# A change to a kernel

A Trainium2 kernel in raw Bass. Each change is traced through the code before it is run; then its result is given, and at the end why.

## The inputs

From the reference program:

~~~python
D_MODEL = 2048
BATCH = 1
SEQ = 256
DEPTH = 1
N_META = 16
BLOCK_Q = 128
D_MIX = D_MODEL
D_ATTN = D_MIX // 2
D_CONV = D_MIX - D_ATTN
ATTN_HEAD_DIM = 128
N_ATTN_HEADS = D_ATTN // ATTN_HEAD_DIM
CONV_GROUP_DIM = 128
N_CONV_GROUPS = D_CONV // CONV_GROUP_DIM
GROUP_DIM = 128
N_GROUPS = D_MIX // GROUP_DIM
CONV_WIDTH = 3
D_FF = -(-8 * D_MODEL // (3 * 256)) * 256
D_IN = 3 * D_ATTN + 3 * D_CONV + N_ATTN_HEADS
EPS = 1e-6
NEG = -1e30
GRID_W = 64
CTX_LEN = 256
MLA_HEADS = 8
MLA_NOPE = 128
MLA_ROPE = 64
MLA_V = 128
MLA_Q_RANK = 512
MLA_KV_RANK = 512
MLA_SCALE = (MLA_NOPE + MLA_ROPE) ** -0.5
ROPE_BASE = 10000.0
NA_HEADS = 4
NA_HEAD_DIM = 128
NA_KH = 8
NA_KW = 16
NA_SCALE = NA_HEAD_DIM ** -0.5
FN_GROUPS = 4
FN_CH = 128
MLA_WIDTH = MLA_HEADS * MLA_V
NA_WIDTH = NA_HEADS * NA_HEAD_DIM
FN_WIDTH = FN_GROUPS * FN_CH
MIX_WIDTH = MLA_WIDTH + NA_WIDTH + FN_WIDTH
IN_SPLITS = (MLA_Q_RANK, MLA_KV_RANK, MLA_ROPE, NA_WIDTH, NA_WIDTH, NA_WIDTH, FN_WIDTH)
def setup_inputs(seed=0):
    out = dict(first_inputs(seed))
    for name, value in second_inputs(seed + 1).items():
        if name != "x":
            out[name + "_2"] = value
    return out
def setup_inputs(seed=0):
    import zlib
    import numpy as np
    out = dict(_drawn_inputs(seed))
    spreads = {}
    factors = {'out_gain': 3.505,
     'norm_ffn': 4.808,
     'final_norm': 2.731,
     'g_attn_2': 8.0,
     'g_ffn_2': 4.315,
     'g_q_2': 8.0,
     'g_kv_2': 8.0,
     'na_rpb_2': 8.0,
     'conv_b_2': 4.97,
     'g_final_2': 2.781}
    for name, (base, spread) in spreads.items():
        noise = np.random.default_rng([zlib.crc32(name.encode()), seed]).standard_normal(out[name].shape)
        drawn = base * np.exp(spread * noise) if base else spread * noise
        out[name] = __import__('jax').numpy.asarray(drawn.astype(out[name].dtype))
    for name, factor in factors.items():
        out[name] = (out[name] * factor).astype(out[name].dtype)
    return out
~~~

## The kernel

This version passes the check below. Parts that the changes do not touch are left out, as marked.

~~~python
from contextlib import ExitStack
import numpy as np
import concourse.bass as bass
from concourse import mybir
F32 = mybir.dt.float32
F32R = mybir.dt.float32r
ALU = mybir.AluOpType
ACT = mybir.ActivationFunctionType
AX_X = mybir.AxisListType.X
P = 128
D = 2048
KT = D // P
NX = 256
NM = 16
N1 = NM + NX
HEADS = 8
# ... lines 17 to 39 left out
    def __init__(self, name, its, halves, c, tiles=2, loop=True, x_at=(), ctx_at=(), tile0=0):
        self.name, self.its, self.halves, self.c, self.tiles = name, its, halves, c, tiles
# ... lines 42 to 49 left out
    for part, its in (("a", 8), ("b", 8), ("c", 6)):
# ... lines 51 to 93 left out
for _n, _w in (("norm_mix", 16), ("out_gain", 16), ("norm_ffn", 16), ("final_norm", 16), ("g_attn", 16),
               ("g_ffn", 16), ("g_final", 16), ("g_q", 4), ("g_kv", 4),
               ("b_mod", MOD_TILES), ("conv1", 24), ("conv2_w0", 88), ("conv2_w1", 88), ("conv2_w2", 88),
               ("conv2_b", 88), ("b_f", 1), ("eps", 1), ("one", 1), ("scratch", 1)):
# ... lines 98 to 101 left out
for _n, _w in (("ident", P), ("mean", P), ("causal", 2 * N1)):
# ... lines 103 to 114 left out
def build(nc, tokens, ctx_tokens, cols_d, tables1_d, tables2_d, stream, mod_stream, c_rows, na_bias_d, w_fnet_d, out):
    stack = ExitStack()
    with stack:
        def sem(name):
            return stack.enter_context(nc.semaphore(name))
# ... lines 120 to 224 left out
        ps = stack.enter_context(nc.psum_tensor("ps", [P, 8, 512], F32))
# ... lines 226 to 229 left out
        def col(name, i=0, n=1):
            return cols[:, COLS[name][0] + i:COLS[name][0] + i + n]
# ... lines 232 to 235 left out
        ident, mean = tab("ident"), tab("mean")
# ... lines 237 to 254 left out
        gm_done = sem("gm_done")
        sq_ready, sq_added = sem("sq_ready"), sem("sq_added")
        mix_hi, mix_lo, mix_row, k_scaled = sem("mix_hi"), sem("mix_lo"), sem("mix_row"), sem("k_scaled")
        stat_ready, std_ready, inv_ready, rstd_ready = sem("stat_ready"), sem("std_ready"), sem("inv_ready"), sem("rstd_ready")
        sum_sq, sum_added, tile0_done = sem("sum_sq"), sem("sum_added"), sem("tile0_done")
        gsum_step, rstd_copied, qsq_ready, kvsq_ready = sem("gsum_step"), sem("rstd_copied"), sem("qsq_ready"), sem("kvsq_ready")
        csq_ready, csq_added = sem("csq_ready"), sem("csq_added")
        kvsq_added, qsq_added = sem("kvsq_added"), sem("qsq_added")
        cxn_ready, cx_hi, cx_done = sem("cxn_ready"), sem("cx_hi"), sem("cx_done")
        xn_ready, xs_hi, xs_ready = sem("xn_ready"), sem("xs_hi"), sem("xs_ready")
        x_final = sem("x_final")
        hg_ready = sem("hg_ready")
        hu_hi, hu_ready = sem("hu_hi"), sem("hu_ready")
        meta_zero = sem("meta_zero")
        f_act, f_dve, cq_psum, cq_ready = sem("f_act"), sem("f_dve"), sem("cq_psum"), sem("cq_ready")
        vt_ready, vtok_ready = sem("vt_ready"), sem("vtok_ready")
        s_ready, s_taken, max_ready, exp_ready = sem("s_ready"), sem("s_taken"), sem("max_ready"), sem("exp_ready")
# ... lines 272 to 278 stand in the diff
        na_bias_ready = sem("na_bias_ready")
        fn_a, fn_ab, fn_b, fn_sp, fn_c = sem("fn_a"), sem("fn_ab"), sem("fn_b"), sem("fn_sp"), sem("fn_c")
        y2_hi, y2_ready = sem("y2_hi"), sem("y2_ready")
        s2_ready, s2_half, max2_ready, nmax2_ready = sem("s2_ready"), sem("s2_half"), sem("max2_ready"), sem("nmax2_ready")
        s2_bias = sem("s2_bias")
        exp2_ready, rsum2_ready, p2_ready = sem("exp2_ready"), sem("rsum2_ready"), sem("p2_ready")
        pt2_psum, pt2_ready, o2_ready = sem("pt2_psum"), sem("pt2_ready"), sem("o2_ready")
        kr_step = sem("kr_step")
        rot_psum, rot_step, rope_ready = sem("rot_psum"), sem("rot_step"), sem("rope_ready")
        fin_gained, fin_psum = sem("fin_gained"), sem("fin_psum")
        fin_half = [sem("fin_half0"), sem("fin_half1")]
        out_done = sem("out_done")
        NORMS = {"mix": (N1, KT), "ffn1": (NX, KT), "ctx": (NX, KT), "final1": (NX, KT), "attn2": (NX, KT),
                 "kv": (2 * NX, 4), "q": (NX, 4), "ffn2": (NX, KT), "final2": (NX, KT)}
        NTH = {name: i for i, name in enumerate(NORMS)}
        STAT = {name: NTH[name] - (NTH[name] > NTH["final1"]) for name in NORMS}
        def token_tiles(name):
            n = NORMS[name][0]
            return [(th, min(P, n - th * P)) for th in range(-(-n // P))]
# ... lines 298 to 333 left out
            if ly.name[:2] == "up":
                n_hid += ly.its * 2
                if ly.name in ("up1s", "up2s") or ly.name[:3] == "up2":
                    n_hv += ly.its * 2
        def run(eng, ly, body):
            if ly.loop:
                with eng.Fori(0, ly.its) as it:
                    body(it)
            else:
                for it in range(ly.its):
                    body(it)
        def ahead(ly, it, hf, j):
            k = ly.base + RING + hf * ly.c + j
            if not ly.loop and k + it * ly.cpi >= N_CHUNKS:
                return None
            if ly.loop:
                return k + it * ly.cpi, k % RING, k // RING + it * (ly.cpi // RING)
# ... lines 351 to 358 stand in the diff
            return tok[:, 190 + 2 * g:190 + 2 * g + 2 * n]
        def ginv(g, n=1):
# ... lines 361 to 372 stand in the diff
            return LY["conv1"].tbase + 4 + n
        def value_bank(g, t):
            return t // 2 if g == 3 else t
        def value_half(g, t):
            return t % 2 * HW if g == 3 else 0
        def score_bank2(hd, qt, local):
            return (4 if hd % 2 == 0 or local else 2) + qt
        def mix_bank2(hd, local):
            if local:
                return 4 if hd == NA_HEADS - 1 else hd % 2
            return hd % 2 if hd < HEADS - 2 else 4 + hd % 2
        def pt_buffer(n):
            return pt2[(n - NA_HEADS) % 2 if n >= NA_HEADS else 0]
        def tiles_done(ly):
            return 1 + (ly.mbase + ly.its * len(ly.dots)) // 2
        block = stack.enter_context(nc.Block())
        @block.sync
        def _(sp_):
# ... lines 391 to 414 left out
            for ly in LAYERS:
                def body(it, ly=ly):
                    for hf in range(ly.halves):
                        for j in range(ly.c):
# ... lines 419 to 427 left out
                            if ly.name == "kv1" and (hf, j) == (1, 2):
                                sp_.dma_start(cbx[:, :, :].rearrange("p a n -> p (a n)"), c_rows[0].partition_broadcast(P))\
# ... lines 430 to 437 left out
                            if ly.name == "conv1" and (hf, j) == (9, 0):
                                sp_.wait_ge(y_ready, HEADS)
                                sp_.dma_start(cbc[:, :, :].rearrange("p a n -> p (a n)"), c_rows[1].partition_broadcast(P))\
# ... lines 441 to 446 left out
            for q in range(4):
                for th in range(2):
                    sp_.wait_ge(fin_half[th], q + 1)
# ... lines 450 to 453 left out
        def _(act):
# ... lines 455 to 463 left out
            def first_taps(ly, it, hf, chunk=None):
                tile0 = HID[ly.name] - HID["up2s"]
                act.wait_ge(chunk_used, (last_chunk(ly, it, hf) if chunk is None else chunk) + 5)
                for t in range(2):
                    c = tile0 + hf * FT + t
                    act.activation(cv[:, t, hf, :], ps[:, 2 * hf + t, 0:NX], ACT.Identity, bias=dcol("conv2_b", it * 2 + c),
                                   scale=dcol("conv2_w1", it * 2 + c)).then_inc(cv_first, 1)
            def load_sqrt():
                act.activation(col("scratch"), col("one"), ACT.Sqrt)
            def token_std(name, bank=4):
                act.wait_ge(stat_ready, STAT[name] + 1)
                for rows, c0, c1 in token_columns(name):
                    src = ps[0:rows, 4:6, 0] if name in ("ffn1", "final1", "ffn2", "final2") else ps[0:rows, bank, c0:c1]
                    ins = act.activation(tok_std(name)[0:rows, c0:c1], src, ACT.Sqrt,
                                         bias=cols[0:rows, COLS["eps"][0]:COLS["eps"][0] + 1])
                ins.then_inc(std_ready, 1)
            def norm_hi(name, dst, shift=None, after=None):
                for k in range(NORMS[name][1]):
# ... lines 482 to 484 left out
                    else:
                        act.activation(dst(k), xn_tile(name, k), ACT.Identity, bias=shift(k)).then_inc(xs_hi, 1)
                    if after is not None:
                        after(k)
            def first_tile(k):
                act.activation(x1(k, 0), h[:, k, :], ACT.Copy, scale=col("norm_mix", k)).then_inc(mix_hi, 1)
# ... lines 491 to 494 left out
            def first_squares(b):
                act.activation(z[:, 32 + 4 * b:36 + 4 * b, :], h[:, 4 * b:4 * b + 4, :], ACT.Square,
# ... lines 497 to 501 left out
            act.activation(gm[:, 0, 0:1], att[:, 0, 0:1], ACT.Square)
# ... lines 503 to 561 left out
            act.activation(fl[0:GR, 1, :], fl[0:GR, 2, :], ACT.Ln, bias=1.0).then_inc(f_act, 1)
# ... lines 563 to 578 left out
                                   ACT.Copy, scale=tok_inv("mix")[0:rows, i % 3:i % 3 + 1]).then_inc(vtok_ready, 1)
            def exps(hd):
                for qt in range(2):
                    u = 2 * hd + qt
                    act.wait_ge(max_ready, u + 1)
                    act.activation(p1[:, hd % 2, qt, :], p1[:, hd % 2, qt, :], ACT.Exp, bias=att[:, 0, u:u + 1],
                                   accum_out=att[:, 1, u:u + 1]).then_inc(exp_ready, 1)
            def normalised(hd):
                for qt in range(2):
                    u = 2 * hd + qt
                    act.wait_ge(rsum_ready, u + 1)
                    act.activation(p1[:, hd % 2, qt, :], p1[:, hd % 2, qt, :], ACT.Copy, scale=att[:, 2, u:u + 1])\
                       .then_inc(p_ready, 1)
            def take_pt(hd):
                act.wait_ge(pt_psum, hd + 1)
                act.activation(pt1[:, 0:2, :], ps[:, 6, :].rearrange("p (k n) -> p k n", k=2), ACT.Copy)
                act.activation(pt1[0:NM, 2, :], ps[0:NM, 7, 0:NX], ACT.Copy).then_inc(pt_ready, 1)
# ... lines 596 to 604 stand in the diff
                    act.wait_ge(conv_u, g + 1)
                    act.activation(z[:, 40 + g, 0:NX], z[:, 32 + g, NM - 2:N1 - 2], ACT.Copy, scale=col("conv1", g)).then_inc(conv_w0, 1)
            def conv_squares(hf):
                kind, g = conv_half(hf)
                if kind == "b":
# ... lines 610 to 618 stand in the diff
                act.activation(out_, gx[:, b % 2 * 4:b % 2 * 4 + 4, :], ACT.Copy).then_inc(gn_hi, 1)
            conv = LY["conv1"]
# ... lines 621 to 626 stand in the diff
                    conv_first(hf - 1)
                if hf < HEADS:
                    normalised(hf)
# ... lines 630 to 647 stand in the diff
            conv_squares(11)
            def plain_hi(n):
                act.activation(unscaled(n)[:, 0, :], hx[:, n, :], ACT.Copy, scale=col("norm_ffn", n)).then_inc(hu_hi, 1)
            def gained(n):
                act.activation(hg[:, n, :], hx[:, n, :], ACT.Copy, scale=gm[:, 2, n:n + 1]).then_inc(hg_ready, 1)
            def final_gained(n):
                act.activation(hg_final[:, n, :], hx[:, n, :], ACT.Copy, scale=col("g_final", n)).then_inc(fin_gained, 1)
            def residual(ly, sums=False, gain=None, after_first=None):
                def squares(it, hf):
                    n0 = it * ly.tpi + 2 * hf
                    if final_half(ly, it, hf):
                        for t in range(2):
                            act.wait_ge(*tiles_added(ly, n0 + t + 1))
                            if ly.name == "out1":
                                plain_hi(n0 + t)
                            if gain is not None:
                                act.activation(gsqb[:, hf % 2, t, :], hx[:, n0 + t, :], ACT.Square, scale=dcol(gain, n0 + t))
                            act.activation(sqb[:, hf % 2, t, :], hx[:, n0 + t, :], ACT.Square,
# ... lines 666 to 673 left out
                    if gain is not None:
                        for t in range(2):
                            act.activation(gsqb[:, hf % 2, t, :],
                                           hx[:, bass.ds(n0 + t, 1), :].rearrange("p a n -> p (a n)"),
                                           ACT.Square, scale=dcol(gain, n0 + t))
                    act.activation(sqb[:, hf % 2, :, :], hx[:, bass.ds(n0, 2), :], ACT.Square,
# ... lines 680 to 689 left out
                def body(it):
                    for hf in range(ly.halves):
# ... lines 692 to 696 left out
                        if ly.name == "out1" and hf == 2:
                            squares(it, 0)
                        if sums and hf >= 1:
                            squares(it, hf - 1)
# ... lines 701 to 703 left out
                    if sums:
                        squares(it, ly.halves - 1)
# ... lines 706 to 756 left out
                def body(it):
                    prepare(ly, it, 0, 0, 3)
                    first_taps(ly, it, 0)
                    prepare(ly, it, 0, 3)
                    prepare(ly, it, 1, 0, 1)
                    for t in range(2):
                        act.wait_ge(bank_free, emptied(ly, it, 0, t))
                        act.activation(sg[:, t, :], cv[:, t, 0, :], ACT.Silu).then_inc(sg_ready, 1)
                    prepare(ly, it, 1, 1, 3)
                    first_taps(ly, it, 1)
                    prepare(ly, it, 1, 3)
                    hidden_hi(ly, it, lambda t: (hv_ready, HV[ly.name] + it * 2 + t + 1))
                run(act, ly, body)
            def ctx_silu(it, hf):
                if hf == 2:
                    silu_rows(cbc, 1)
                if hf == 5:
# ... lines 774 to 780 stand in the diff
            residual(LY["out1"], sums=True, after_first=ctx_silu)
            def ctx_squares(it):
                act.wait_ge(ctx_in, 16 * (it + 1))
                act.wait_ge(csq_added, it + 1)
                act.activation(csq[:, :, :], cx[:, bass.ds(it * 2, 2), :], ACT.Square, scale=KT ** -0.5).then_inc(csq_ready, 1)
            def ctx_square(it, hf):
                if hf == 1:
                    act.wait_ge(ctx_in, 16 * (it + 7))
                    act.wait_ge(csq_added, it + 8)
                    act.activation(csq[:, 0, :], cx[:, bass.ds(it + 12, 1), :].rearrange("p a n -> p (a n)"), ACT.Square,
                                   scale=KT ** -0.5).then_inc(csq_ready, 1)
            plain_part()
            gated1("a", ctx_squares)
            load_sqrt()
            residual(LY["dn1a"], after_first=ctx_square)
            token_std("ctx")
            gated1("b")
            residual(LY["dn1b"])
            gated1("c")
            def ctx_hi(it, hf):
# ... lines 801 to 804 left out
                for t in range(2):
                    ins = act.activation(hs2[:, 1, bass.ds(n0 + t, 1), 0, :].rearrange("p a n -> p (a n)"),
                                         cx[:, bass.ds(n0 + t, 1), :].rearrange("p a n -> p (a n)"), ACT.Identity,
                                         bias=modx[:, bass.ds(n0 + t + M_SHIFT1, 1)])
# ... lines 809 to 814 left out
            act.activation(tok_std("attn2")[:, 0:2], tok[:, 74:76], ACT.Sqrt, bias=col("eps")).then_inc(std_ready, 1)
# ... lines 816 to 823 left out
            act.activation(kvsq[:, :, :], zj[:, 0:4, :], ACT.Square, scale=0.5).then_inc(kvsq_ready, 1)
            plain(LY["kr"])
            def latents(it, hf):
                if (it, hf) == (0, 1):
                    token_std("kv")
                if (it, hf) == (1, 0):
# ... lines 830 to 832 left out
                    act.activation(sq[:, 1, 0:4 * NX].rearrange("p (k n) -> p k n", k=4), zx[:, 0:4, :], ACT.Square, scale=0.5)\
# ... lines 834 to 840 left out
            def exps2(first, hd, scale, local):
# ... lines 842 to 847 left out
                for qt in range(2):
# ... lines 849 to 851 left out
                    act.activation(p2[:, hd % 2, qt, :], src, ACT.Exp, bias=att[:, 0, u % 16:u % 16 + 1],
# ... lines 853 to 921 left out
            def ffn2_hi(first, tiles):
                for k in range(first, first + tiles):
                    act.wait_ge(xn_ready, SPLIT["ffn2"] + k + 1)
                    act.activation(hs[:, k, 0, :], hg[:, k, :], ACT.Identity, bias=mod[:, M_SHIFT2 + k:M_SHIFT2 + k + 1]).then_inc(xs_hi, 1)
# ... lines 926 to 953 left out
        def _(pe):
# ... lines 955 to 1010 left out
            def token_stats(name, sums, bank=4, last=True):
                if NTH[name] >= 1:
                    pe.wait_ge(std_ready, NTH[name])
                for th, rows in token_tiles(name):
                    for i, x in enumerate(sums):
                        ins = pe.matmul(ps[0:rows, bank, th:th + 1], x[:, th * P:th * P + rows], mean[:, 0:1],
# ... lines 1017 to 1019 left out
            def spread(name, bank, values=None):
                pe.wait_ge(inv_ready, NTH[name] + 1)
                for th, rows in token_tiles(name):
                    ins = pe.matmul(ps[:, bank, th * P:th * P + rows], (tok_inv(name) if values is None else values)[0:rows, th:th + 1].to_broadcast([rows, P]),
                                    ident[0:rows, 0:rows], start=True, stop=True)
                ins.then_inc(rstd_ready, 1)
            def residual_stats(name, norm, gain=False, before_last=None):
# ... lines 1027 to 1032 left out
                for i in range(last + 1):
# ... lines 1034 to 1037 left out
                    for total, part, c0 in kinds:
                        x = total[:, i, :] if i < tiles else part[:, 1, i - tiles, :]
                        for th in range(2):
                            ins = pe.matmul(ps[:, 4 + c0 + th, 0:1], x[:, th * P:th * P + P], mean[:, 0:1],
# ... lines 1042 to 1114 left out
                        gates_by_token()
            def scores(hd):
                row = pick[:, hd:hd + 1].to_broadcast([P, P])
                if hd == 0:
                    pe.wait_ge(f_dve, 9)
                pe.wait_ge(bank_free, LY["q1"].tbase + 4 + hd + 1)
                pe.wait_ge(k_scaled, 2)
                for qt in range(2):
                    q0 = NM + qt * P
                    if hd == 0:
                        pe.wait_ge(cq_ready, 1)
                    else:
                        pe.wait_ge(s_taken, 2 * (hd - 1) + qt + 1)
                    s = ps[:, 4 + qt, 0:N1]
                    pe.matmul(s, z[:, 16 + hd, q0:q0 + P], z[:, hd, :], start=True, stop=False)
                    pe.matmul(s, row, flr[:, 0, :], start=False, stop=True).then_inc(s_ready, 1)
            def transposed(hd):
                pe.wait_ge(p_ready, 2 * hd + 2)
                if hd >= 1:
                    pe.wait_ge(y_ready, hd)
                for qt in range(2):
                    for kt in range(2):
                        pe.transpose(ps[:, 6, kt * NX + qt * P:kt * NX + qt * P + P],
                                     p1[:, hd % 2, qt, kt * P:kt * P + P], ident)
                    ins = pe.transpose(ps[0:NM, 7, qt * P:qt * P + P], p1[:, hd % 2, qt, 2 * P:N1], ident)
                ins.then_inc(pt_psum, 1)
            def mix(hd):
                pe.wait_ge(pt_ready, hd + 1)
                for kt in range(3):
# ... lines 1144 to 1191 stand in the diff
                conv_piece(hf, 3)
            def project(ly, xs, x_ready=None):
                def body(it):
                    for hf in range(ly.halves):
                        triple(ly, it, hf, NX, xs, x_ready if hf == 0 else None)
                run(pe, ly, body)
            def pair_of(x):
                return lambda kt: (x[:, kt, 0, :], x[:, kt, 1, :])
            def opener(bank, x):
                pe.matmul(ps[:, bank, :].rearrange("p (a n) -> p a n", a=2), x[:, 0, 0:P], x, start=True, stop=True)
            def out_piece(hf, j, turn):
                piece(LY["out1"], 0, hf, j, NX, lambda kt: (ys(kt)[:, 0, :], ys(kt)[:, 1, :]),
                      (lambda kt: (gn_ready, kt // 4 + 1)) if hf < 2 else None, turn=turn)
# ... lines 1205 to 1214 stand in the diff
                        opener(7, ysh[:, 0])
                    out_piece(hf, j, 4 * hf + j)
            def first_norm(j):
                if j == 1:
                    residual_stats("out1", "ffn1")
                if j == 2:
                    spread("ffn1", 5)
                    opener(7, unscaled(0))
            ly = LY["up1s"]
            for it in range(ly.its):
                for hf in range(ly.halves):
                    triple(ly, it, hf, NX, lambda kt: (unscaled(kt)[:, 0, :], unscaled(kt)[:, 1, :]),
                           (lambda kt: (hu_ready, kt + 1)) if it == 0 and hf == 0 else None,
                           after_chunk=first_norm if it == 0 and hf == 0 else None)
            def gated_part(tag, part, first_tile):
                project(LY["up" + tag + part], pair_of(hs), lambda kt: (xs_ready, first_tile + kt + 1))
            def down_part(tag, part):
# ... lines 1232 to 1457 left out
            def by_token_final(first, tiles):
                for k in range(first, first + tiles):
                    pe.wait_ge(fin_gained, k + 1)
                    for th in range(2):
                        ins = pe.transpose(ps[:, OUT_BANKS[k // 4][th], k % 4 * P:k % 4 * P + P],
                                           hg_final[:, k, th * P:th * P + P], ident)
# ... lines 1464 to 1475 left out
        def _(dve):
# ... lines 1477 to 1484 left out
            def mod_dot(ly, it, m):
# ... lines 1486 to 1510 left out
                bias = cols[:, bass.ds(tile + COLS["b_mod"][0], 1)]
                dve.wait_ge(wm_used, n + 3)
                if not x_only:
                    dve.wait_ge(ctx_dot, nc_ + 1)
                    dve.scalar_tensor_tensor(modx[:, bass.ds(tile, 1)], mp[:, 1, 0:1], mp[:, 1, 1:2], bias, ALU.add, ALU.add)
                dve.scalar_tensor_tensor(mod[:, bass.ds(tile, 1)], mine[:, 0:1], mine[:, 1:2], bias, ALU.add, ALU.add)\
# ... lines 1517 to 1534 left out
            def token_inv(name):
                dve.wait_ge(std_ready, NTH[name] + 1)
                for rows, c0, c1 in token_columns(name):
                    ins = dve.reciprocal(tok_inv(name)[0:rows, c0:c1], tok_std(name)[0:rows, c0:c1])
# ... lines 1539 to 1570 left out
            def first_lo_tile(k):
                dve.wait_ge(mix_hi, k + 1)
                dve.scalar_tensor_tensor(x1(k, 1), h[:, k, :], col("norm_mix", k), x1(k, 0).bitcast(F32),
# ... lines 1574 to 1585 left out
            def scale_k(first):
                dve.tensor_tensor(z[:, first:first + 4, :], z[:, first:first + 4, :],
                                  mix_r[:, :].rearrange("p (a n) -> p a n", a=1).to_broadcast([P, 4, N1]), ALU.mult).then_inc(k_scaled, 1)
# ... lines 1589 to 1596 left out
            split_lo(2, 2)
            split_lo(3, 3)
            first_rest(2)
            prepare(kv, 0, 0, 0, 1)
            first_rest(3)
            prepare(kv, 0, 0, 1)
            prepare(kv, 0, 1)
            prepare(kv, 0, 2, 0, 1)
            dve.wait_ge(sq_ready, 2)
            add_squares(32, 36, 4)
            prepare(kv, 0, 2, 1, 2)
            dve.wait_ge(sq_ready, 4)
            add_squares(40, 44, 4)
            prepare(kv, 0, 2, 2, 3)
            dve.wait_ge(sq_added, 2)
            add_squares(32, 40, 4)
            dve.wait_ge(sq_added, 3)
# ... lines 1614 to 1619 stand in the diff
            prepare(kv, 0, 3, 0, 3)
            token_inv("mix")
            prepare(kv, 0, 3, 3)
            for hf in range(4, kv.halves):
                prepare(kv, 0, hf)
                if hf == 4:
                    dve.wait_ge(mix_row, 1)
                    dve.wait_ge(bank_free, 4 + 2 * 4)
                    scale_k(0)
                if hf == 5:
                    scale_k(4)
            prepare(LY["f1"], 0, 0)
            dve.wait_ge(chunk_used, last_chunk(LY["f1"], 0, 0) + 5)
            dve.tensor_copy(fl[0:32, 0, :], ps[32:GR, 6, 0:N1]).then_inc(f_dve, 1)
            dve.tensor_copy(fl[32:GR, 0, :], ps[0:32, 6, 0:N1]).then_inc(f_dve, 1)
            dve.wait_ge(f_dve, 2)
            dve.tensor_tensor(fl[0:GR, 0, :], ps[0:GR, 6, 0:N1], fl[0:GR, 0, :], ALU.add).then_inc(f_dve, 1)
# ... lines 1637 to 1681 left out
            def conv_taps(hf):
# ... lines 1683 to 1685 left out
                dve.scalar_tensor_tensor(dst, z[:, 32 + g, NM - 1:N1 - 1], col("conv1", 8 + g), dst, ALU.mult, ALU.add)\
                   .then_inc(conv_step, 1)
                dve.wait_ge(conv_step, 3 * g + 1)
                dve.scalar_tensor_tensor(dst, z[:, 32 + g, NM:N1], col("conv1", 16 + g), dst, ALU.mult, ALU.add)\
# ... lines 1690 to 1695 left out
                for t in range(2):
                    dve.wait_ge(conv_step, 3 * (g + t) + 3)
                    dve.tensor_tensor(z[:, 24 + g + t, NM:N1], ps[:, (2 * hf + t) % 4, 2:NX + 2], z[:, 40 + g + t, 0:NX],
                                      ALU.mult).then_inc(bank_free, 1)
            def masked(hd):
                for qt in range(2):
                    u = 2 * hd + qt
                    dve.wait_ge(s_ready, u + 1)
                    dve.scalar_tensor_tensor(p1[:, hd % 2, qt, :], ps[:, 4 + qt, 0:N1],
                                             cq[:, qt, hd:hd + 1], causal[:, qt, :], ALU.add, ALU.add).then_inc(s_taken, 1)
                for qt in range(2):
                    u = 2 * hd + qt
                    dve.wait_ge(s_taken, u + 1)
                    dve.tensor_reduce(att[:, 0, u:u + 1], p1[:, hd % 2, qt, :], AX_X, ALU.max, negate=True)\
                       .then_inc(max_ready, 1)
            def inverse_sums(hd):
                for qt in range(2):
# ... lines 1713 to 1726 stand in the diff
                part = ysh[:, 4 * b:4 * b + 4] if b < 2 else ysc[:, 4 * b - 8:4 * b - 4]
                dve.wait_ge(gn_hi, b + 1)
                dve.tensor_tensor(part[:, :, 1, :], gx[:, b % 2 * 4:b % 2 * 4 + 4, :], part[:, :, 0, :].bitcast(F32),
                                  ALU.subtract).then_inc(gn_ready, 1)
            conv = LY["conv1"]
            for hf in range(conv.halves):
                if hf >= 1:
                    if conv_half(hf - 1)[0] == "u":
                        conv_input(hf - 1)
                    else:
                        conv_output(hf - 1)
                if hf < HEADS:
# ... lines 1739 to 1744 stand in the diff
                if hf >= 1 and conv_half(hf - 1)[0] == "u":
                    conv_taps(hf - 1)
# ... lines 1747 to 1762 stand in the diff
            prepare(conv, 0, 11, 3)
            def plain_lo(n):
                dve.wait_ge(hu_hi, n + 1)
                dve.scalar_tensor_tensor(unscaled(n)[:, 1, :], hx[:, n, :], col("norm_ffn", n), unscaled(n)[:, 0, :].bitcast(F32),
                                         ALU.mult, ALU.subtract).then_inc(hu_ready, 1)
            def residual(ly, gate=None, sums=False, gsums=False, before=None, after=None, free=None):
                halves = ly.its * ly.halves
                def add_tiles(it, hf, last):
                    if final_half(ly, it, hf):
                        dve.wait_ge(tile0_done, list(SUMS).index(ly.name) + 1)
                    else:
                        dve.wait_ge(chunk_used, last + 5)
                    for t in range(2):
                        if t == 1:
                            dve.wait_ge(chunk_used, last + 5)
                        n = it * ly.tpi + 2 * hf + t
                        hk = h[:, bass.ds(n, 1), NM:N1].rearrange("p a n -> p (a n)")
                        made = ps[:, (2 * hf + t) % 4, 0:NX]
                        if gate is None:
                            dve.tensor_tensor(hk, made, hk, ALU.add).then_inc(bank_free, 1)
                        else:
                            dve.scalar_tensor_tensor(hk, made, mod[:, bass.ds(gate + n, 1)], hk, ALU.mult, ALU.add)\
                               .then_inc(bank_free, 1)
                def first_two(it):
                    gn_apply(8, 4)
# ... lines 1788 to 1794 stand in the diff
                    gn_rest(3)
                    clear_sums()
                    add_last(0, 1)
                    prepare(ly, it, 0, 3)
                    prepare(ly, it, 1, 0, 2)
                    add_tiles(it, 0, ly.base + 6)
                    prepare(ly, it, 1, 2, 3)
                    add_tiles(it, 1, ly.base + 7)
                    prepare(ly, it, 1, 3)
                def body(it):
                    for hf in range(ly.halves):
                        if ly.name == "out1" and hf < 2:
                            if hf == 1:
                                first_two(it)
                            continue
                        if before is not None:
                            before(it, hf)
# ... lines 1812 to 1875 left out
            def ffn1_scaled(b):
                if b >= 1:
                    dve.wait_ge(xs_ready, 4 * b)
                for k in range(4 * b, 4 * b + 4):
                    dve.scalar_tensor_tensor(ffn1_rows(k), hx[:, k, :], col("norm_ffn", k), ps[:, 5, 0:NX], ALU.mult, ALU.mult)\
# ... lines 1881 to 1952 left out
            dve.scalar_tensor_tensor(gm[:, 1, :], modx[:, M_SCALE1:M_SCALE1 + KT], 1.0, col("g_attn", 0, KT), ALU.add, ALU.mult)\
               .then_inc(gm_done, 1)
            dve.scalar_tensor_tensor(gm[:, 0, :], mod[:, M_SCALE1:M_SCALE1 + KT], 1.0, col("g_attn", 0, KT), ALU.add, ALU.mult)\
               .then_inc(gm_done, 1)
            dve.wait_ge(gm_done, 2)
            dve.tensor_tensor(gm[:, 0, :], gm[:, 0, :], col("final_norm", 0, KT), ALU.mult).then_inc(gm_done, 1)
            dve.wait_ge(rstd_ready, NTH["ctx"] + 1)
            def one(x, n):
                return x[:, bass.ds(n, 1), :].rearrange("p a n -> p (a n)")
            def ctx_scale(it, hf):
                for t in range(2):
                    n = it * LY["dn1b"].tpi + 2 * hf + t
                    ins = dve.scalar_tensor_tensor(one(cx, n), one(cx, n), gm[:, 1, bass.ds(n, 1)], ps[:, 6, 0:NX],
# ... lines 1966 to 1970 left out
            def ctx_lo(it, hf):
# ... lines 1972 to 1974 left out
                for t in range(2):
                    n = it * LY["dn1c"].tpi + 2 * hf + t
                    part = hs2[:, 1, bass.ds(n, 1), :, :].rearrange("p a b n -> p (a b) n")
                    ins = dve.scalar_tensor_tensor(part[:, 1, :], one(cx, n), modx[:, bass.ds(n + M_SHIFT1, 1)], part[:, 0, :].bitcast(F32),
# ... lines 1979 to 1994 left out
            def scale_x(first, tiles):
                dve.wait_ge(rstd_ready, NTH["attn2"] + 1)
                for k in range(first, first + tiles):
                    dve.scalar_tensor_tensor(hx[:, k, :], hx[:, k, :], col("final_norm", k), ps[:, 5, 0:NX], ALU.mult, ALU.mult)\
# ... lines 1999 to 2024 left out
            def latent_scaled(name, src, rs):
                for k in range(4):
                    dve.scalar_tensor_tensor(src[:, k, :], src[:, k, :], col("g_" + name, k), rs, ALU.mult, ALU.mult)\
# ... lines 2028 to 2055 left out
            dve.scalar_tensor_tensor(gm[:, 2, :], mod[:, M_SCALE2:M_SCALE2 + KT], 1.0, col("g_ffn", 0, KT), ALU.add, ALU.mult)\
# ... lines 2057 to 2078 left out
            def normalised2(first, hd):
                for qt in range(2):
                    u = 2 * (first + hd) + qt
                    dve.wait_ge(exp2_ready, u + 1)
                    dve.reciprocal(att[:, 2, u % 16:u % 16 + 1], att[:, 1, u % 16:u % 16 + 1]).then_inc(rsum2_ready, 1)
# ... lines 2084 to 2099 left out
            window = tab("na_mask").rearrange("p (a n) -> p a n", a=1).to_broadcast([P, 32, 64])
# ... lines 2101 to 2149 left out
            cos4 = cos.rearrange("p (a n) -> p a n", a=1).to_broadcast([P, 4, NX])
            sin2 = sin.rearrange("p (a n) -> p a n", a=1).to_broadcast([P, 2, NX])
# ... lines 2152 to 2194 left out
            def ffn2_scaled(first, tiles):
                rs = ps[:, 5, 0:NX].rearrange("p (a n) -> p a n", a=1).to_broadcast([P, tiles, NX])
# ... lines 2197 to 2263 left out
def tables():
    t = {"ident": np.eye(P), "mean": np.full((P, P), 1 / P)}
# ... lines 2266 to 2286 left out
    first = np.clip(w - 8, 0, 48)
# ... lines 2288 to 2291 left out
def kernel(**inputs):
# ... lines 2293 to 2354 left out
    packed = [columns(vectors[n]) if n in vectors else b_f if n == "b_f" else np.full((P, 1), {"eps": EPS, "one": 1.0, "scratch": 0.0}[n], np.float32)
# ... lines 2356 to 2360 left out
    bias = np.stack([toeplitz[:, 7 - r:11 - r] for r in range(4)], 1)
    na_bias = bias.reshape(NA_HEADS, 2, 2, 4, 64, 64).transpose(2, 4, 0, 1, 3, 5).reshape(P, NA_HEADS, 2, NX)
# ... lines 2363 to 2376 left out
    for name in arrays:
        arrays[name] = np.ascontiguousarray(arrays[name])
        args.append(nc.dram_tensor("in_" + name, arrays[name].shape, F32, kind="ExternalInput").ap())
    args.append(nc.dram_tensor("out_tokens", (2, P, D), F32, kind="ExternalOutput").ap())
# ... lines 2381 to 2383 left out
~~~

## The check

Each version is built for the chip and then run in the instruction-level simulator with its race detector on. The run must end, and the outputs must be finite and agree with the reference within bounds. A version can fail by a data race, a semaphore race, a deadlock, NaN or inf, wrong values, a read of memory that it has not written, or a refusal by the build. The simulator fills memory that was never written with NaN and refuses most reads of bytes that still belong to an earlier tile. The race detector takes semaphore waits and drains, with what follows from them, as order. Queue order serves between TensorE's matmuls and transposes, except in the row-tile case below; on another engine it does not order a compute instruction's write after an earlier compute instruction's read, whatever the distance. It also counts as data races, when nothing orders them, two engines on one PSUM bank and 32-partition quadrant, reads included; two matmuls from different row tiles of one tiling mode into one bank and quadrant; and two Pool instructions in which different Q7 cores both read or both write the same 16 partitions, the cores being counted from each operand's start partition. A wait on an engine's compute instruction covers its earlier compute instructions. Most reads of SBUF or PSUM bytes last written under another tensor's name are refused, padding included.

## Change 1, to the kernel above

~~~diff
--- before.py
+++ after.py
@@ -272,7 +272,9 @@
         rsum_ready, p_ready = sem("rsum_ready"), sem("p_ready")
         pt_psum, pt_ready, o_ready, y_ready = sem("pt_psum"), sem("pt_ready"), sem("o_ready"), sem("y_ready")
         conv_u, conv_w0, conv_step, conv_sq = sem("conv_u"), sem("conv_w0"), sem("conv_step"), sem("conv_sq")
-        gn_stat, conv_stat, gn_std, gn_r, gn_bc = sem("gn_stat"), sem("conv_stat"), sem("gn_std"), sem("gn_r"), sem("gn_bc")
+        gn_stat, conv_stat, gn_std, gn_r, gn_last = sem("gn_stat"), sem("conv_stat"), sem("gn_std"), sem("gn_r"), sem("gn_last")
+        gn_one = sem("gn_one")
+        gn_out, gn_bc = [sem("gn_out0"), sem("gn_out1")], [sem("gn_bc0"), sem("gn_bc1"), sem("gn_bc2")]
         gn_y, gn_hi, gn_ready = sem("gn_y"), sem("gn_hi"), sem("gn_ready")
         sg_ready, hv_ready, hid_hi, hid_ready = sem("sg_ready"), sem("hv_ready"), sem("hid_hi"), sem("hid_ready")
         cv_first, cv_step, rstd_kept = sem("cv_first"), sem("cv_step"), sem("rstd_kept")
@@ -351,8 +353,15 @@
             return k + it * ly.cpi, (k + it * ly.cpi) % RING, (k + it * ly.cpi) // RING
         def last_chunk(ly, it, hf):
             return ly.base + (hf + 1) * ly.c - 1 + it * ly.cpi
-        def head_sq(hd):
-            return z[:, 46 + hd % 2, 0:NX]
+        GN_GROUPS = (6, 8)
+        GN_READS = ((0, 6), (6, 2), (8, 6))
+        gn_lines = [nc.dram_tensor(f"gn_lines{b}", (GN_GROUPS[b], NX), F32, kind="Internal").ap() for b in range(2)]
+        def gn_tiles(g, n=1):
+            return z[:, (8 if g < 8 else 32) + g:(8 if g < 8 else 32) + g + n, 0:NX]
+        def gn_means(b):
+            return ps[:, 4:6, N1:N1 + P] if b == 0 else ps[:, 5, 0:NX].rearrange("p (a n) -> p a n", a=2)
+        def gn_line(b):
+            return z[0:GN_GROUPS[b], 32 + b, 0:NX]
         def gstat(g, n=1):
             return ps[:, 4, 480 + 2 * g:480 + 2 * g + 2 * n]
         def gstd(g, n=1):
@@ -361,12 +370,10 @@
             return tok[:, 222 + 2 * g:222 + 2 * g + 2 * n]
         def conv_half(hf):
             return ("b", 2 * (hf // 3)) if hf % 3 == 2 else ("u", 2 * (hf // 3) + hf % 3)
-        def gn_bank(g):
-            if g < 8:
-                return 5 + g // 2 if g < 6 else 5
-            return {8: 6, 10: 7, 12: 5, 14: 4}[g - g % 2]
         def gn_row(g):
-            return ps[:, gn_bank(g), g % 2 * NX:g % 2 * NX + NX]
+            if g >= 14:
+                return ps[:, 4, g % 2 * NX:g % 2 * NX + NX]
+            return gn_tiles(g)[:, 0, :]
         def ys(g):
             return ysh[:, g] if g < 8 else ysc[:, g - 8]
         def conv_freed(n):
@@ -596,9 +603,7 @@
             def take_y(hd):
                 act.wait_ge(o_ready, hd + 1)
                 act.activation(z[:, 16 + hd, NM:N1], ps[:, 7, NX:2 * NX], ACT.Copy)
-                if hd >= 2:
-                    act.wait_ge(gn_stat, hd - 1)
-                act.activation(head_sq(hd), ps[:, 7, NX:2 * NX], ACT.Square).then_inc(y_ready, 1)
+                act.activation(z[:, 8 + hd, 0:NX], ps[:, 7, NX:2 * NX], ACT.Square).then_inc(y_ready, 1)
             def conv_first(hf):
                 kind, g = conv_half(hf)
                 if kind == "u":
@@ -610,9 +615,21 @@
                     for t in range(2):
                         act.wait_ge(bank_free, conv_freed(2 * hf + t + 1))
                         act.activation(z[:, 40 + g + t, 0:NX], z[:, 24 + g + t, NM:N1], ACT.Square).then_inc(conv_sq, 1)
-            def gn_root(first, groups, stat):
-                act.wait_ge(*stat)
-                act.activation(gstd(first, groups), gstat(first, groups), ACT.Sqrt, bias=col("eps")).then_inc(gn_std, 1)
+            def gn_root(b):
+                n = GN_GROUPS[b]
+                act.wait_ge(gn_stat, b + 1)
+                act.activation(gn_line(b).rearrange("p (a n) -> p a n", a=2), gn_means(b)[0:n], ACT.Sqrt, bias=col("eps")[0:n]).then_inc(gn_std, 1)
+            def gn_write(b):
+                act.wait_ge(gn_r, b + 1)
+                act.dma_start(gn_lines[b], gn_line(b)).then_inc(gn_out[b], 16)
+            def gn_read(k):
+                first, n = GN_READS[k]
+                b = min(k, 1)
+                act.wait_ge(gn_out[b], 16)
+                act.dma_start(gn_tiles(first, n), gn_lines[b][first - 6 * b:first - 6 * b + n].partition_broadcast(P)).then_inc(gn_bc[k], 16)
+            def gn_root_last():
+                act.wait_ge(conv_stat, 2)
+                act.activation(gstd(14, 2), gstat(14, 2), ACT.Sqrt, bias=col("eps")).then_inc(gn_std, 1)
             def gn_high(b):
                 act.wait_ge(gn_y, 4 * b + 4)
                 out_ = ysh[:, 4 * b:4 * b + 4, 0, :] if b < 2 else ysc[:, 4 * b - 8:4 * b - 4, 0, :]
@@ -621,6 +638,8 @@
             for hf in range(conv.halves):
                 if hf >= 1:
                     prepare(conv, 0, hf - 1, 3)
+                if hf == 10:
+                    gn_write(1)
                 if hf < HEADS:
                     exps(hf)
                 if hf >= 1:
@@ -630,18 +649,25 @@
                 prepare(conv, 0, hf, 0, 1)
                 if hf >= 1:
                     conv_squares(hf - 1)
+                if hf == HEADS:
+                    gn_write(0)
                 if hf == 10:
                     gn_high(0)
                 prepare(conv, 0, hf, 1, 2)
                 if hf < HEADS:
                     take_pt(hf)
+                if hf == 7:
+                    gn_root(0)
                 if hf == HEADS:
-                    gn_root(0, HEADS, (gn_stat, HEADS))
+                    gn_read(0)
                 if hf == 10:
-                    gn_root(HEADS, 6, (conv_stat, 6))
+                    gn_read(1)
+                    gn_read(2)
                 prepare(conv, 0, hf, 2, 3)
                 if hf < HEADS:
                     take_y(hf)
+                if hf == 9:
+                    gn_root(1)
                 if hf == 11:
                     gn_high(1)
             prepare(conv, 0, 11, 3)
@@ -774,7 +800,7 @@
                     load_sqrt()
             gn_high(2)
             prepare(LY["out1"], 0, 0, 0, 2)
-            gn_root(14, 2, (conv_stat, 8))
+            gn_root_last()
             prepare(LY["out1"], 0, 0, 2)
             gn_high(3)
             prepare(LY["out1"], 0, 1)
@@ -1144,48 +1170,47 @@
                     ins = pe.matmul(ps[:, 7, NX:2 * NX], vtok[:, kt, hd * P:hd * P + P], pt1[:, kt, :],
                                     start=kt == 0, stop=kt == 2)
                 ins.then_inc(o_ready, 1)
-            def group_stats(g, squares):
-                for th in range(2):
-                    ins = pe.matmul(gstat(g)[:, th:th + 1], squares[:, th * P:th * P + P], mean[:, 0:1], start=True, stop=True)
-                return ins
-            def head_stats(hd):
-                pe.wait_ge(y_ready, hd + 1)
-                pe.wait_ge(s_taken, min(2 * hd + 3, 2 * HEADS))
-                group_stats(hd, head_sq(hd)).then_inc(gn_stat, 1)
-            def conv_stats(g):
-                for t in range(2):
-                    pe.wait_ge(conv_sq, g + t + 1)
-                    group_stats(HEADS + g + t, z[:, 40 + g + t, 0:NX]).then_inc(conv_stat, 1)
-            def gn_spread(first, groups):
-                for g in range(first, first + groups):
+            def group_stats(b):
+                if b == 0:
+                    pe.wait_ge(gn_one, 3)
+                    pe.wait_ge(y_ready, 6)
+                else:
+                    pe.wait_ge(y_ready, HEADS)
+                    pe.wait_ge(conv_sq, 6)
+                    pe.wait_ge(s_taken, 2 * HEADS)
+                n = GN_GROUPS[b]
+                for r in range(n):
+                    one = z[:, 16, 7 - r:15 - r].rearrange("p (a n) -> p a n", a=1).to_broadcast([P, 16, 8])
+                    for th in range(2):
+                        ins = pe.matmul(gn_means(b)[:, th, :], one, gn_tiles(6 * b + r)[:, 0, th * P:th * P + P],
+                                        start=r == 0, stop=r == n - 1)
+                ins.then_inc(gn_stat, 1)
+            def last_stats():
+                for g in (14, 15):
+                    pe.wait_ge(conv_sq, g - 7)
+                    for th in range(2):
+                        ins = pe.matmul(gstat(g)[:, th:th + 1], z[:, 32 + g, th * P:th * P + P], mean[:, 0:1], start=True, stop=True)
+                    ins.then_inc(conv_stat, 1)
+            def last_spread():
+                pe.wait_ge(gn_r, 3)
+                for g in (14, 15):
                     for th in range(2):
                         ins = pe.matmul(gn_row(g)[:, th * P:th * P + P], ginv(g)[:, th:th + 1].to_broadcast([P, P]), ident,
                                         start=True, stop=True)
-                    if g % 2:
-                        ins.then_inc(gn_bc, 1)
+                ins.then_inc(gn_last, 1)
             def conv_piece(hf, j):
                 piece(LY["conv1"], 0, hf, j, NX + 2, lambda kt: (x1((kt + 4) % KT, 0, NM - 2), x1((kt + 4) % KT, 1, NM - 2)))
             for hf in range(LY["conv1"].halves):
                 if hf < HEADS:
                     scores(hf)
                 conv_piece(hf, 0)
-                if 1 <= hf <= HEADS:
-                    head_stats(hf - 1)
-                if hf in (4, 7, 10):
-                    conv_stats(2 * (hf // 3) - 2)
-                if hf == 9:
-                    pe.wait_ge(gn_r, 1)
-                    gn_spread(0, 6)
-                if hf == 10:
-                    pe.wait_ge(gn_y, 2)
-                    gn_spread(6, 2)
-                if hf == 11:
-                    pe.wait_ge(gn_r, 2)
-                    pe.wait_ge(gn_y, 8)
-                    gn_spread(8, 6)
+                if hf == 7:
+                    group_stats(0)
                 conv_piece(hf, 1)
                 if hf < HEADS:
                     transposed(hf)
+                if hf == 9:
+                    group_stats(1)
                 conv_piece(hf, 2)
                 if hf < HEADS:
                     mix(hf)
@@ -1205,10 +1230,9 @@
             for turn, (hf, j) in enumerate(OUT_ORDER):
                 out_piece(hf, j, turn)
                 if turn == 1:
-                    conv_stats(6)
+                    last_stats()
                 if turn == 3:
-                    pe.wait_ge(gn_r, 3)
-                    gn_spread(14, 2)
+                    last_spread()
             for hf in range(2, LY["out1"].halves):
                 for j in range(4):
                     if (hf, j) == (2, 1):
@@ -1614,6 +1638,9 @@
             add_squares(32, 34, 2)
             dve.wait_ge(sq_added, 4)
             add_squares(32, 33, 1)
+            dve.memset(z[:, 16, 0:7], 0.0).then_inc(gn_one, 1)
+            dve.memset(z[:, 16, 7:8], 1.0 / P).then_inc(gn_one, 1)
+            dve.memset(z[:, 16, 8:15], 0.0).then_inc(gn_one, 1)
             dve.memset(vtok[:, 2, :], 0.0).then_inc(meta_zero, 1)
             dve.memset(pt1[:, 2, :], 0.0).then_inc(meta_zero, 1)
             prepare(kv, 0, 2, 3)
@@ -1713,14 +1740,20 @@
                     u = 2 * hd + qt
                     dve.wait_ge(exp_ready, u + 1)
                     dve.reciprocal(att[:, 2, u:u + 1], att[:, 1, u:u + 1]).then_inc(rsum_ready, 1)
-            def gn_inverse(n, first, groups):
-                dve.wait_ge(gn_std, n + 1)
-                dve.reciprocal(ginv(first, groups), gstd(first, groups)).then_inc(gn_r, 1)
+            def gn_inverse(b):
+                dve.wait_ge(gn_std, b + 1)
+                dve.reciprocal(gn_line(b), gn_line(b)).then_inc(gn_r, 1)
+            def gn_inverse_last():
+                dve.wait_ge(gn_std, 3)
+                dve.reciprocal(ginv(14, 2), gstd(14, 2)).then_inc(gn_r, 1)
             def gn_apply(first, groups):
                 for g in range(first, first + groups):
                     if g >= 8:
                         dve.wait_ge(gn_ready, g // 4 - 1)
-                    dve.wait_ge(gn_bc, g // 2 + 1)
+                    if g >= 14:
+                        dve.wait_ge(gn_last, 1)
+                    else:
+                        dve.wait_ge(gn_bc[0 if g < 6 else 1 if g < 8 else 2], 16)
                     dve.scalar_tensor_tensor(gx[:, g % 8, :], z[:, 16 + g, NM:N1], col("out_gain", g),
                                              gn_row(g), ALU.mult, ALU.mult).then_inc(gn_y, 1)
             def gn_rest(b):
@@ -1739,6 +1772,8 @@
                     masked(hf)
                 if hf >= 1:
                     prepare(conv, 0, hf - 1, 3)
+                if hf == 10:
+                    gn_inverse(1)
                 if hf < HEADS:
                     inverse_sums(hf)
                 prepare(conv, 0, hf, 0, 1)
@@ -1747,16 +1782,15 @@
                 if hf == 9:
                     gn_apply(0, 4)
                 if hf == 10:
+                    gn_rest(0)
+                if hf == 11:
                     gn_apply(6, 2)
-                    gn_rest(0)
                 prepare(conv, 0, hf, 1, 2)
                 if hf == 9:
                     gn_apply(4, 2)
                 prepare(conv, 0, hf, 2, 3)
-                if hf == HEADS:
-                    gn_inverse(0, 0, HEADS)
-                if hf == 10:
-                    gn_inverse(1, HEADS, 6)
+                if hf == 7:
+                    gn_inverse(0)
                 if hf == 11:
                     gn_rest(1)
             conv_output(11)
@@ -1788,7 +1822,7 @@
                     prepare(ly, it, 0, 0, 1)
                     gn_rest(2)
                     prepare(ly, it, 0, 1, 2)
-                    gn_inverse(2, 14, 2)
+                    gn_inverse_last()
                     gn_apply(12, 2)
                     prepare(ly, it, 0, 2, 3)
                     gn_apply(14, 2)
~~~

### Trace

1. The diff, hunk by hunk.
- Semaphores: `gn_last`, `gn_one`, `gn_out[2]`, `gn_bc[3]` come in.
- Helpers: `gn_tiles` (z 14.. for g=6,7, z 40+ for g≥8), `gn_means` (banks 4 and 5, columns 272:400, or bank 5, columns 0:256), `gn_line` (z 32, 33), DRAM `gn_lines`; `gn_row` now points at z, or at bank 4 for g≥14.
- ACT `take_y` squares into z 8+hd.
- ACT `gn_root`, `gn_write`, `gn_read`, `gn_root_last`, with their places at hf 7 to 10 and in out1.
- PE `group_stats`, `last_stats`, `last_spread` replace per-head statistics and spreads.
- DVE memsets of z[:, 16, 0:15].
- DVE `gn_inverse`, `gn_apply` waits, and the moved calls.

2. The stationary operand. `one = z[:, 16, 7 - r:15 - r]` is 8 columns; the 1/P at column 7 sits at offset r. Broadcast to [P, 16, 8] it gives 128 columns, and output partitions with m % 8 == r receive the mean of tile r; all others receive 0. Three memsets fill columns 0:7, 7:8 and 8:15, and `gn_one >= 3` orders them. Scores read z 16 from NM=16, and `take_y` writes from 16, so printed lines leave 0:15 alone. The layout is right, provided that the 6 or 8 matmuls of one output really accumulate.

3. Does accumulation hold for b=0? `gn_means(0)[:, th, :]` is bank 4 for th=0 and bank 5 for th=1, columns 272:400.
- r=0: start on bank 4, start on bank 5.
- r=1..5: start=False on each.
Each bank sees one start, then five adds. The two starts are in different banks, so neither clears the other. The score groups in those banks (start, then stop, adjacent) are complete by then. The sums are right: row r holds group r.

4. Does it hold for b=1? `gn_means(1)` is `ps[:, 5, 0:NX]` viewed as a=2, so th=0 is bank 5 columns 0:128 and th=1 is bank 5 columns 128:256. Both share one bank and all four quadrants. The loop puts r outside and th inside, with `start=r == 0`:
- r=0, th=0: start. Bits cleared, columns 0:128 written, row 0 = mean of group 6 (tokens 0:127), bits set.
- r=0, th=1: start. The Trainium skill (PSUM page) says first_mm clears the has_written bits of the whole 2 KiB bank on every quadrant written. Bits of columns 0:128 are now clear; columns 128:256 are written and set.
- r=1, th=0: start=False, bits clear, so the output overwrites. Rows with m % 8 == 1 receive group 7; row 0 receives 0. Group 6's partial is gone.
- r=1, th=1: bits set, adds properly.
- r=2..7: both halves add; th=0 keeps rows 1..7 and row 0 stays 0.
Final: rows 1..7 right in both halves; row 0 right for tokens 128:255 and exactly 0 for tokens 0:127.

5. Is that zero consumed? `gn_root(1)` reads `gn_means(1)[0:8]`, takes Sqrt with bias eps = 1e-6, so row 0 gives 1e-3 on tokens 0:127. `gn_inverse(1)` yields 1000. `gn_write(1)` stores it in gn_lines1 row 0. `gn_read(1)`: first=6, n=2, b=1, rows 0:2 into z 14, 15. `gn_apply(6, 2)` multiplies y of head 6 by `gn_row(6)` = z 14. So head 6 for half the tokens is scaled by 1000 in place of its inverse RMS. It is finite and far off, and goes through ysh into out1.

6. PSUM conflict at `group_stats(0)`? It runs after `scores(7)` and `conv_piece(7, 0)`, waiting for `gn_one` and `y_ready >= 6` only; the removed `head_stats` waited on s_taken. `scores(7)` itself needs s_taken 13 and 14, so heads up to 6 are read. DVE `masked(7)` still reads banks 4 and 5. On DVE, `masked(7)` precedes `prepare(conv, 0, 7, 0, 1)`; the piece's wait covers it only if it includes a low part that DVE makes after `masked(7)`. The body of `piece` is left out, so this stays possible but unproven. For b=1 the wait `s_taken >= 16` is explicit.

7. Reads of bank 4/5 by `gn_root(0)` (ACT, hf 7) against later PE writes: `group_stats(1)` writes bank 5 at hf 9 and waits `conv_sq >= 6`. ACT issues the third pair of `conv_squares` at hf 9, after `gn_root(0)`; a wait on them covers earlier ACT compute instructions. It closes.

8. DMA path. `gn_write(0)` at hf 8 waits `gn_r >= 1`; DVE gives it at the end of hf 7. `gn_read` waits `gn_out[b] >= 16`, the full count, as the Trainium skill requires for a dependent DMA. `gn_bc[0..2]` each carry one DMA of 16, and `gn_apply` picks 0 for g<6, 1 for 6 and 7, 2 for 8..13. `gn_read(2)`: lines1 rows 2:8 into z 40..45, whose squares PE has consumed, ordered by gn_stat, gn_std, gn_r and gn_out. No semaphore is shared between DMAs.

9. Deadlock? PE at hf 7 needs y_ready 6, given by `take_y(5)` at hf 5. At hf 9 it needs conv_sq 6, produced by `conv_squares(8)` at hf 9 before prepare(9, 1, 2), needing bank_free from `conv_output(8)`, which DVE does first at hf 9. `gn_root(1)` comes late in hf 9, `gn_inverse(1)` early in hf 10, `gn_write(1)` early in hf 10, `gn_apply(6, 2)` at hf 11. No cycle in the printed lines.

10. Last pair. `gstat(14, 2)` is bank 4 columns 508:512, each matmul a lone start, so clearing bits does no harm. `last_spread` waits gn_r 3 before overwriting them. `gn_last` reaches 1 once, and `gn_apply` waits for 1. It closes.

11. Weighing: the loss of row 0 in step 4 is certain on every schedule, since PE issues these matmuls in order, and the chip raises no error. The race of step 6 is only possible and is probably covered by the chunk wait. The forecast is finite wrong values, from head 6's normalisation over tokens 0:127.

Verdict before the run: it gives wrong values (chance of passing: 4 in 100).

### Result

The version was refused by the build.

~~~text
AssertionError: matmul: the stationary operand (lhsT) lowers to [[13056, 128], [0, 16], [1, 8]], which must be a [K, M] pattern with exactly one free dimension (got 3 dims including the partition dim); slice or rearrange lhsT so its free dims merge (the compiler back end: "RHS AP can only have one free dimension")
  line 2415, in kernel: build(nc, *args)
  line 979, in build: @block.tensor
  line 1208, in _: group_stats(0)
  line 1185, in group_stats: ins = pe.matmul(gn_means(b)[:, th, :], one, gn_tiles(6 * b + r)[:, 0, th * P:th * P + P],
~~~

## Trying a fix

The message gives the stationary pattern as [[13056, 128], [0, 16], [1, 8]]: 128 partitions, then the 16 repeats and 8 columns that `to_broadcast([P, 16, 8])` makes in change 1's `one`. A step of 0 cannot merge with a step of 1, so two free dimensions remain. The 8-column slice alone suffices, since `gn_root` reads only rows 0:6 or 0:8; the output must then name 8 partitions. Two more faults stand in the same function. By step 4 the second start in bank 5 loses row 0's first half, so this fix lets each half finish before the next starts. Also, conv chunks are likely prepared well ahead, so `conv_piece(7, 0)` need not order `masked(7)`, which reads banks 4 and 5, before `group_stats(0)`. The removed `head_stats` waited on `s_taken`; the fix gives both batches that wait.

~~~diff
--- before.py
+++ after.py
@@ -1178,10 +1178,10 @@
                     pe.wait_ge(y_ready, HEADS)
                     pe.wait_ge(conv_sq, 6)
-                    pe.wait_ge(s_taken, 2 * HEADS)
+                pe.wait_ge(s_taken, 2 * HEADS)
                 n = GN_GROUPS[b]
-                for r in range(n):
-                    one = z[:, 16, 7 - r:15 - r].rearrange("p (a n) -> p a n", a=1).to_broadcast([P, 16, 8])
-                    for th in range(2):
-                        ins = pe.matmul(gn_means(b)[:, th, :], one, gn_tiles(6 * b + r)[:, 0, th * P:th * P + P],
+                for th in range(2):
+                    for r in range(n):
+                        one = z[:, 16, 7 - r:15 - r]
+                        ins = pe.matmul(gn_means(b)[0:8, th, :], one, gn_tiles(6 * b + r)[:, 0, th * P:th * P + P],
                                         start=r == 0, stop=r == n - 1)
                 ins.then_inc(gn_stat, 1)
~~~

The stationary operand becomes [128, 8] with one free dimension, and column r still selects group r. With the halves outermost, a later start clears only bits of finished sums. `scores(7)` precedes the `s_taken` wait on TensorE and `masked(7)` needs nothing later from it, so no cycle appears. The remaining risk lies in what the build refusal hid: the broadcast DMA shapes, the left-out writers of z tile 16's first columns, and earlier users of z tiles 8 to 15. Chance of passing: 77 in 100.

The patched version passed the check.

The run confirms that the patched version builds and passes the check; it was not run on a chip. The patch cures the fault for the check. It gives up the 16-fold repeat, so the sums land on 8 partitions rather than 128, of which `gn_root` reads the first 6 or 8. The loop swap and the earlier `s_taken` wait were not tested alone, and the wait's need rests on a guess at how far ahead chunks are prepared, since the bodies of `prepare` and `piece` are left out.

## Why change 1 failed

The deciding rule comes from the message: outside the DoubleRow modes, a stationary operand has its partition dimension and exactly one free dimension, so its free dimensions must merge, with the outer step equal to the inner step times the inner count. Here that would have to be 8. Before the change, the statistics matmuls took a plain slice of the squares as the stationary operand and `mean[:, 0:1]` as the moving one, so the question did not arise.

Each of those matmuls was also a lone start and stop, so a later start cleared only the bits of finished values. Sums built over several matmuls lose that protection when two of them are open at once in one bank and quadrant. By the PSUM page of the Trainium skill, a start clears the bits of the whole 2 KiB bank in the quadrants that it writes, and a later matmul without a start overwrites where a bit is clear. Step 4 applies this rule rightly.

On a chip. The build refuses this version, so no program exists and nothing reaches a chip.

The trace in hindsight. Step 2 went wrong. It quoted the broadcast to [P, 16, 8], worked out which output partitions get the mean, and closed with "The layout is right". It took the 128 columns as one M dimension and did not test whether the two free dimensions merge. The other stationary broadcasts printed, `pick[:, hd:hd + 1].to_broadcast([P, P])`, `ginv(g)[:, th:th + 1].to_broadcast([P, P])` and the one to `[rows, P]` in `spread`, each have a single free dimension.

Step 4 found a second fault, which the build refusal kept from being run. Step 11 then rested the forecast of finite wrong values on it, although the build came first. The possible race of step 6 was not run either: the patched version waits for `s_taken` in both batches, and no run shows whether the first batch needed that.

To carry over. When a change builds a matmul's stationary operand with a broadcast or rearrange, outside the DoubleRow modes, write out its step and count pairs and check that the free dimensions merge into one (they cannot unless the outer step is equal to inner step times inner count, dimensions of count 1 aside) before working out what values it holds.
